# A change to a kernel

A Trainium2 kernel in raw Bass. Each change is traced through the code before it is run; then its result is given, and at the end why.

## The inputs

From the reference program:

~~~python
D_MODEL = 1024
BATCH = 1
SEQ = 512
DEPTH = 2
HEAD_DIM = 64
GM_GROUPS = 4
GM_CHUNK = 128
GM_WIDTH = GM_GROUPS * HEAD_DIM
DA_HEADS = 4
DA_QK_DIM = HEAD_DIM // 2
DA_V_DIM = HEAD_DIM
DA_QK_WIDTH = DA_HEADS * 2 * DA_QK_DIM
DA_WIDTH = DA_HEADS * DA_V_DIM
NSA_HEADS = 8
NSA_KV_GROUPS = 2
NSA_WIDTH = NSA_HEADS * HEAD_DIM
NSA_KV_WIDTH = NSA_KV_GROUPS * HEAD_DIM
CMP_LEN = 32
CMP_STRIDE = 16
CMP_HIDDEN = 256
SLC_LEN = 64
SLC_TOPK = 16
WIN = 512
FORCE_BONUS = 1000.0
Q_BLOCK = 128
SLC_Q_BLOCK = 64
D_FF = 2816
ROPE_THETA = 10000.0
EPS = 1e-6
N_MOD = 9
D_MIX = GM_WIDTH + DA_WIDTH + NSA_WIDTH
IN_WIDTHS = (GM_WIDTH, GM_WIDTH,
             DA_QK_WIDTH, DA_QK_WIDTH, DA_WIDTH,
             NSA_WIDTH, NSA_KV_WIDTH, NSA_KV_WIDTH, NSA_KV_WIDTH,
             NSA_KV_WIDTH, NSA_KV_WIDTH, NSA_KV_WIDTH, 3 * NSA_HEADS)
D_IN = 2 * GM_WIDTH + 2 * DA_QK_WIDTH + DA_WIDTH + NSA_WIDTH + 6 * NSA_KV_WIDTH + 3 * NSA_HEADS
DEPTH_2 = 1
D_MIX_2 = D_MODEL
def setup_inputs(seed=0):
    out = dict(first_inputs(seed))
    for name, value in second_inputs(seed + 1).items():
        if name != "x":
            out[name + "_2"] = value
    return out
def setup_inputs(seed=0):
    import zlib
    import numpy as np
    out = dict(_drawn_inputs(seed))
    spreads = {}
    factors = {'gm_ln_g': 5.217, 'da_lambda': 8.0, 'da_sub_g': 4.984, 'nsa_cmp_pe': 28.253}
    for name, (base, spread) in spreads.items():
        noise = np.random.default_rng([zlib.crc32(name.encode()), seed]).standard_normal(out[name].shape)
        drawn = base * np.exp(spread * noise) if base else spread * noise
        out[name] = __import__('jax').numpy.asarray(drawn.astype(out[name].dtype))
    for name, factor in factors.items():
        out[name] = (out[name] * factor).astype(out[name].dtype)
    return out
~~~

## The kernel

This version passes the check below. Parts that the changes do not touch are left out, as marked.

~~~python
import math
from contextlib import ExitStack
import numpy as np
import concourse.bass as bass
from concourse import mybir
F32 = mybir.dt.float32
U32 = mybir.dt.uint32
F32R = mybir.dt.float32r
BF16 = mybir.dt.bfloat16
ALU = mybir.AluOpType
ACT = mybir.ActivationFunctionType
X = mybir.AxisListType.X
P = 128
D = 1024
S = 512
L = 2
KD = D // P
TT = S // P
# ... lines 19 to 25 left out
ALPHA = 2 ** 0.25
# ... lines 27 to 30 left out
C_IDENT, C_ONES, C_BLK, C_MASK, C_ROTD, C_ROTN = 0, 128, 256, 384, 512, 640
# ... lines 32 to 45 left out
    def add(self, ins):
        ins.then_inc(self.sem, 1)
        self.n += 1
# ... lines 49 to 58 left out
def semaphores(nc, ctx, names, stage):
    sems = {}
# ... lines 61 to 63 left out
        sems[n] = own if many else own[0]
# ... lines 65 to 69 left out
class Handover:
    def __init__(self):
        self.before, self.now = None, None
    def take(self, nc, stage, names):
        ctx = ExitStack()
        self.now = (ctx, semaphores(nc, ctx, names, stage))
        return self.now[1]
# ... lines 77 to 82 left out
        self.before = self.now
# ... lines 84 to 99 left out
        M = T.sems.take(nc, "first", "lc_c lc_silu lc_const lc_x*2 lc_par m_row*8 m_dot m_ch m_pre n_sq n_sum n_root n_rstd "
                                "w_in*4 w_hi w_lo")
# ... lines 102 to 177 left out
S_SEMS = "w_in*2 w_hi w_lo w_mm "
Q_SEMS = "n_sq n_acc n_sum n_root n_rstd "
class Stream:
    def __init__(self, nc, T, M, first):
        self.nc, self.T, self.M, self.first = nc, T, M, first
# ... lines 183 to 191 left out
            pe.sem_inc(self.M["w_mm"], 4)
# ... lines 193 to 197 left out
    def round(self, act, i, j):
        act.wait_ge(self.M["w_in"][j % 2], i * 32 + 16 * (j // 2) + 16)
        act.wait_ge(self.M["w_mm"], i * 4 + j + 1)
        self.nc.scalar.activation(self.T.whi[:, j % 4], self.T.wraw[:, j % 2], ACT.Copy).then_inc(self.M["w_hi"], 1)
# ... lines 202 to 229 left out
def keep_busy(nc, T, pe, out, n, width=S):
    for _ in range(n):
        nc.tensor.matmul(out[:, 0:width], T.const[:, C_IDENT:C_IDENT + P], T.const[:, 0:width], start=True, stop=True,
                         skip_group_check=True)
class Sums:
    def __init__(self, nc, T, M, acc, sq, ps):
        self.nc, self.T, self.M, self.acc, self.sq, self.ps = nc, T, M, acc, sq, ps
# ... lines 237 to 242 left out
    def add(self, pool, o):
        pool.wait_ge(self.M["n_sq"], o + 1)
        if o >= 2:
            pool.wait_ge(self.M["n_acc"], o - 1)
        self.nc.gpsimd.tensor_tensor(self.acc, self.acc, self.sq[:, o % 2], ALU.add).then_inc(self.M["n_acc"], 1)
# ... lines 248 to 253 left out
    def root(self, act):
        act.wait_ge(self.M["n_sum"], 1)
        self.nc.scalar.activation(self.T.root[:, :], self.ps[:, 0:TT], ACT.Sqrt, bias=self.T.eps[:, 0:1]).then_inc(self.M["n_root"], 1)
    def rstd(self, dve):
        dve.wait_ge(self.M["n_root"], 1)
        widen(self.nc, self.T, dve, self.M["n_rstd"])
    def spread(self, pe):
        spread(self.nc, self.T, pe, self.M["n_rstd"], self.T.psN)
def token_sums(nc, T, out, x, first, last):
    for t in range(TT):
        mm = nc.tensor.matmul(out[:, t:t + 1], x[:, t * P:(t + 1) * P], T.const[:, C_ONES:C_ONES + 1],
                              start=first and t == 0, stop=last and t == TT - 1, skip_group_check=True)
    return mm
def widen(nc, T, dve, sem):
    nc.vector.reciprocal(T.inv[:, :], T.root[:, :]).then_inc(sem, 1)
    dve.wait_ge(sem, 1)
    wide = T.wide[:, :].rearrange("p (t m) -> p t m", t=TT)
    for a in range(2):
        nc.vector.tensor_copy(wide[:, 2 * a:2 * a + 2], T.inv[:, 2 * a:2 * a + 2].unsqueeze(2).to_broadcast([P, 2, P])
                              ).then_inc(sem, 1)
def spread(nc, T, pe, sem, out):
    for t in range(TT):
        pe.wait_ge(sem, t // 2 + 2)
        mm = nc.tensor.matmul(out[:, t * P:(t + 1) * P], T.wide[:, t * P:(t + 1) * P], T.const[:, C_IDENT:C_IDENT + P],
                              start=True, stop=True, skip_group_check=True)
    return mm
N_SEMS = "n_u n_hi n_lo "
def norm_split(nc, T, M, u, hi, lo, gain, shift, act=None, dve=None):
# ... lines 282 to 300 left out
        nc.vector.tensor_tensor(lo[:, k], x[:, k], hi[:, k].bitcast(F32), ALU.subtract).then_inc(M["x_lo"], 1)
# ... lines 302 to 305 left out
def ffn(nc, T, layer, which):
# ... lines 307 to 311 left out
    EARLY = 0 if which else 7
# ... lines 313 to 317 left out
    with ExitStack() as ctx:
        M = T.sems.take(nc, f"ffn{which}", FFN_SEMS)
        sb = lambda n, s, t=F32: ctx.enter_context(nc.sbuf_tensor(n + T.tag + str(which), s, t))
# ... lines 321 to 329 left out
        c3.enter_context(nc.sbuf_tensor("f_hold" + T.tag + str(which), [P, 2 * (KF - KL), S], F32R))
        sg = sb("f_sg", [P, 2, S])
# ... lines 332 to 340 left out
        psD = ctx.enter_context(nc.psum_tensor("f_psD" + T.tag + str(which), [P, 2, S], F32))
        W = Stream(nc, T, M, layer * LAYER_T + (FFN_T + PROJ_T + OUT_T if which else 0))
# ... lines 343 to 510 left out
def proj_mix(nc, T, layer):
    with ExitStack() as ctx:
        M = T.sems.take(nc, "proj_mix", N_SEMS + S_SEMS + "n_h p_rope p_wt p_tmm p_tout z_act z_dve "
                                "r_w r_rot r_t1 r_rope r_ch r_var r_root r_tri r_vn r_gelu r_sq r_sg r_y r_sig "
                                "c_w1 c_pe c_zero c_mm1 c_silu c_turn c_hid c_mm2 c_k c_rot")
        sb = lambda n, s, t=F32: ctx.enter_context(nc.sbuf_tensor(n + T.tag, s, t))
# ... lines 517 to 520 left out
        st = sb("r_st", [P, 3, 16])
# ... lines 522 to 532 left out
        W = Stream(nc, T, M, layer * LAYER_T + FFN_T)
        psZ = ctx.enter_context(nc.psum_tensor("p_psZ" + T.tag, [P, 2, S], F32))
        psT = ctx.enter_context(nc.psum_tensor("p_psT" + T.tag, [P, 2, S], F32))
# ... lines 536 to 549 left out
        with nc.Block() as block:
# ... lines 551 to 727 left out
            def _(dve):
# ... lines 729 to 748 left out
                for t in range(TT):
                    for c, (c0, cn) in enumerate(chunks):
                        dve.wait_ge(M["p_tmm"], 2 * t + c + 1)
                        nc.vector.tensor_copy(T.tok[:, t, c0:c0 + cn], psT[:, c, 0:cn]).then_inc(M["p_tout"], 1)
# ... lines 753 to 773 left out
                nc.vector.tensor_scalar(st[:, 1], st[:, 1], 1.0 / HD, EPS, ALU.mult, ALU.add).then_inc(M["r_var"], 1)
# ... lines 775 to 819 left out
        T.sems.leave()
def soft_attention(nc, T):
# ... lines 822 to 826 left out
    SLOTS, LAG = 4, 3
# ... lines 828 to 840 left out
    with ExitStack() as ctx:
        M = T.sems.take(nc, "soft_attention", "a_s a_nm a_e a_rc a_pr a_ch a_t a_te a_td a_pv a_o "
                                "a_cs a_cm a_ce a_cp a_ct a_cte a_gate b_sq b_sum b_mean b_root b_wide b_mm b_y")
        sb = lambda n, s: ctx.enter_context(nc.sbuf_tensor(n + T.tag, s, F32))
# ... lines 845 to 854 left out
        root = sb("a_root", [P, 16])
        rstd = sb("a_rstd", [P, 16])
# ... lines 857 to 860 left out
        psS = ctx.enter_context(nc.psum_tensor("a_psS" + T.tag, [P, 2, 2, S], F32))
        psT = ctx.enter_context(nc.psum_tensor("a_psT" + T.tag, [P, 2, S], F32))
        psO = ctx.enter_context(nc.psum_tensor("a_psO" + T.tag, [P, S], F32))
# ... lines 864 to 867 left out
        with nc.Block() as block:
            @block.sync
            def _(sp):
                T.sems.zero_before(sp)
# ... lines 872 to 980 left out
            def _(act):
                def exps(g):
# ... lines 983 to 986 left out
                    for h in range(2):
# ... lines 988 to 990 left out
                        nc.scalar.activation(pb[:, g % SLOTS, h, 0:n], psS[:, g % 2, h, 0:n], ACT.Exp,
                                             bias=nm[:, g % SLOTS, h:h + 1], scale=1.0,
                                             accum_out=total).then_inc(M["a_e"], 1)
                def take_turned(g):
# ... lines 995 to 999 left out
                    nc.scalar.activation(PT[:, v % 2, s, 0, 0:i + 1, :].rearrange("p k q -> p (k q)"),
                                         psT[:, n % 2, 0:(i + 1) * P], ACT.Copy).then_inc(M["a_te"], 1)
                for g in range(G + LAG):
# ... lines 1003 to 1011 left out
                    if u == 5 and 1 - DA_TILES <= t <= 0:
                        n = t + DA_TILES - 1
                        act.wait_ge(M["a_o"], n + 1)
                        nc.scalar.activation(sq[:, n], oT[:, n], ACT.Square).then_inc(M["b_sq"], 1)
                    if t == 1 and u == 0:
                        act.wait_ge(M["b_mean"], 1)
                        nc.scalar.activation(root[:, :], root[:, :], ACT.Sqrt, bias=T.eps[:, 0:1]).then_inc(M["b_root"], 1)
# ... lines 1019 to 1033 left out
            def _(dve):
# ... lines 1035 to 1048 left out
                def weights(g):
# ... lines 1050 to 1060 left out
                    else:
                        nc.vector.reciprocal(rc[:, q], sm[:, q]).then_inc(M["a_rc"], 1)
                def take_turned(g):
# ... lines 1064 to 1068 left out
                    nc.vector.tensor_copy(PT[:, v % 2, s, 1, 0:i + 1, :].rearrange("p k q -> p (k q)"),
                                          psT[:, n % 2, 0:(i + 1) * P]).then_inc(M["a_td"], 1)
                def cmp_maxima(t):
# ... lines 1072 to 1082 left out
                    nc.vector.tensor_tensor(csv, csv, top, ALU.subtract).then_inc(M["a_cm"], 1)
# ... lines 1084 to 1095 left out
                def out(t):
                    dve.wait_ge(M["a_pv"], TT * (t + 1))
                    to = oT[:, t] if t < DA_TILES else T.y[:, 4 + t - DA_TILES]
                    nc.vector.tensor_copy(to, psO[:, :]).then_inc(M["a_o"], 1)
                def da_mean():
# ... lines 1101 to 1103 left out
                    nc.vector.tensor_tensor(root[:, :], root[:, :], inv[:, :], ALU.mult).then_inc(M["b_mean"], 1)
# ... lines 1105 to 1138 left out
        T.sems.leave()
def out_proj(nc, T, at):
    with ExitStack() as ctx:
        M = T.sems.take(nc, "out_proj", S_SEMS + Q_SEMS + "x_hi x_lo o_res o_pre")
        yh = ctx.enter_context(nc.sbuf_tensor("o_yh" + T.tag, [P, KD, S], F32R))
        yl = ctx.enter_context(nc.sbuf_tensor("o_yl" + T.tag, [P, KD, S], F32R))
        acc = ctx.enter_context(nc.sbuf_tensor("o_acc" + T.tag, [P, S], F32))
        sq = ctx.enter_context(nc.sbuf_tensor("o_sq" + T.tag, [P, 2, S], F32))
        pre = ctx.enter_context(nc.sbuf_tensor("o_pre" + T.tag, [P, 16], F32))
        W = Stream(nc, T, M, at)
        ps = ctx.enter_context(nc.psum_tensor("o_ps" + T.tag, [P, 4, S], F32))
        Q = Sums(nc, T, M, acc[:, :], sq, T.psN)
        with nc.Block() as block:
            @block.sync
            def _(sp):
                T.sems.zero_before(sp)
# ... lines 1155 to 1160 left out
            def _(act):
                W.ahead(act=act)
                for k in range(KD):
                    nc.scalar.activation(yh[:, k], T.y[:, k], ACT.Copy).then_inc(M["x_hi"], 1)
                W.round(act, 0, 3)
                nc.scalar.activation(pre[:, 0:1], T.eps[:, 0:1], ACT.Sqrt).then_inc(M["o_pre"], 1)
# ... lines 1167 to 1183 left out
            def _(pe):
# ... lines 1185 to 1187 left out
                for n in range(2, OUT_T):
                    if n >= 4:
                        pe.wait_ge(M["o_res"], n - 3)
# ... lines 1191 to 1195 left out
            def _(dve):
                split(nc, M, T.y, yh, yl, dve)
                for o in range(KD):
                    dve.wait_ge(M["w_mm"], o + 5)
                    xt = T.xT[:, o]
                    nc.vector.scalar_tensor_tensor(xt, ps[:, o % 4], T.mod[:, o + 40:o + 41], xt, ALU.mult,
                                                   ALU.add).then_inc(M["o_res"], 1)
                Q.rstd(dve)
        T.sems.leave()
Z_TILES = ("G0", "G1", "A0", "A1", "Q0", "K0", "PI0", "PI1", "Q1", "K1", "CH0", "CH1", "GC0", "GC1", "GB0", "GB1")
BY_DVE = ("A0", "A1", "GC0", "GC1", "GB0", "GB1")
MIX_T = 16 + KD
def second_mix(nc, T):
    NZ2 = len(Z_TILES)
# ... lines 1210 to 1217 left out
    for s in range(NZ2):
# ... lines 1219 to 1224 left out
    widths = [P * (i + 1) for i in range(TT)]
    starts = [sum(widths[:i]) for i in range(TT)]
    with ExitStack() as ctx:
# ... lines 1228 to 1234 stand in the diff
        y = sb("m_y", [P, KD, S])
        wt = sb("m_wt", [P, KD, 256])
        tok = sb("m_tok", [P, TT, 256])
        qk = sb("m_qk", [P, 4, S])
        sg = sb("m_sg", [P, 2, S])
        chs = sb("m_chs", [P, 2, S])
        stay = sb("k_stay", [P, 2, sum(widths)])
        take = sb("k_take", [P, 2, sum(widths)])
# ... lines 1243 to 1249 left out
        diag = sb("v_diagb", [P, 2, W31 - TAPS, P])
# ... lines 1251 to 1253 left out
        psZ = ctx.enter_context(nc.psum_tensor("m_psZ", [P, 2, S], F32))
        psS = ctx.enter_context(nc.psum_tensor("k_psS", [P, 2, S], F32))
        psT = ctx.enter_context(nc.psum_tensor("k_psT", [P, 2, S], F32))
        psO = ctx.enter_context(nc.psum_tensor("k_psO", [P, S], F32))
# ... lines 1258 to 1263 stand in the diff
        ident = T.const[:, C_IDENT:C_IDENT + P]
        ones = T.const[:, C_ONES:C_ONES + P]
        c256 = T.const[:, C_BLK256:C_BLK256 + P]
        outs = [psZ[:, 0], psZ[:, 1], psS[:, 0], psS[:, 1]]
# ... lines 1268 to 1275 left out
        with nc.Block() as block:
            @block.sync
            def _(sp):
                T.sems.zero_before(sp)
# ... lines 1280 to 1289 left out
            def _(pe):
# ... lines 1291 to 1342 left out
                for s in range(NZ2 + 1):
# ... lines 1344 to 1368 left out
                    if s == 14:
                        pe.wait_ge(M["v_conv"], 2 * TAPS + 2)
                        pe.wait_ge(M["v_dc"], 4)
                        for a in range(2):
                            mm = nc.tensor.matmul(psD[:, :], c256, h[:, a], start=a == 0, stop=a == 1)
                        mm.then_inc(M["v_mu"], 1)
                    if s == NZ2:
                        pe.wait_ge(M["v_sq"], 2)
                        for a in range(2):
                            mm = nc.tensor.matmul(psD[:, :], c256, sg[:, a], start=a == 0, stop=a == 1)
# ... lines 1379 to 1382 left out
                W.pair(pe, psZ, xh, xl, M["x_lo"], NZ2, KD, ORDER)
                pe.wait_ge(M["k_sig"], 2 * U)
                for o in range(2, KD):
                    if o >= 4:
# ... lines 1387 to 1401 stand in the diff
                def taken_from(name, out, func=ACT.Copy):
                    if name[0] == "V":
                        act.wait_ge(M["v_tmm"], int(name[1]) + 1)
                        src = bank(name)[:, 0:256]
                    else:
                        act.wait_ge(M["w_mm"], Z_TILES.index(name) + 5)
                        src = bank(name)
                    nc.scalar.activation(out, src, func).then_inc(M["z_act"], 1)
                def odds(un):
# ... lines 1411 to 1414 left out
                    for out, sign in ((stay, -scale), (take, scale)):
                        nc.scalar.activation(out[:, hd % 2, cols], psS[:, un % 2, 0:widths[i]], ACT.Sigmoid,
                                             scale=sign).then_inc(M["k_sig"], 1)
                def take_turned(un):
# ... lines 1419 to 1422 left out
                    nc.scalar.activation(PT[:, 0:i + 1, i * P:(i + 1) * P],
                                         psT[:, un % 2, 0:(i + 1) * P].rearrange("p (k q) -> p k q", q=P),
                                         ACT.Copy).then_inc(M["k_te"], 1)
                def diags(lo, hi):
                    for n in range(lo, hi):
                        a, tap = divmod(n, W31 - TAPS)
                        w = q1[:, Q_CAW + 31 * a + TAPS + tap:Q_CAW + 31 * a + TAPS + tap + 1]
                        nc.scalar.activation(diag[:, a, tap], ident, ACT.Copy, scale=w).then_inc(M["v_diag"], 1)
                def high(k):
                    nc.scalar.activation(xh[:, k], y[:, k], ACT.Copy).then_inc(M["x_hi"], 1)
                for k in range(KD):
                    act.wait_ge(M["x_f"], k + 1)
                    nc.scalar.activation(xh[:, k], T.xT[:, k], ACT.Copy).then_inc(M["x_hi"], 1)
                W.round(act, 0, 3)
                diags(0, 2 * (W31 - TAPS))
                for s in range(2, NZ2 + 1):
# ... lines 1439 to 1456 left out
                    if s in (6, 8):
                        a = (s - 6) // 2
                        act.wait_ge(M["v_dmm"], a + 1)
                        nc.scalar.activation(sg[:, a], psD[:, :], ACT.Copy).then_inc(M["v_dc"], 1)
# ... lines 1461 to 1465 left out
                    if s == 15:
                        for a in range(2):
                            act.wait_ge(M["v_cen"], a + 1)
                            nc.scalar.activation(sg[:, a], h[:, a], ACT.Square).then_inc(M["v_sq"], 1)
                act.wait_ge(M["w_mm"], NZ2 + 4)
# ... lines 1471 to 1479 left out
                nc.scalar.activation(T.rstd[:, :], psD[:, :], ACT.Sqrt, bias=T.eps[:, 1:2]).then_inc(M["v_root"], 1)
                act.wait_ge(M["k_o"], 2)
                high(7)
                for a in range(2):
                    act.wait_ge(M["v_nrm"], a + 1)
                    nc.scalar.activation(h[:, a], h[:, a], ACT.Silu, scale=q1[:, Q_NG + a:Q_NG + a + 1],
# ... lines 1486 to 1500 stand in the diff
                for buf, pad in ((u, PADA), (pin, PADP), (sumA, PADP), (sumB, PADP)):
                    nc.gpsimd.memset(buf[:, :, 0:pad], 0.0).then_inc(M["v_pad"], 1)
                def add(out, src, a, by):
                    nc.gpsimd.tensor_tensor(out[:, a, PADP:], src[:, a, PADP:], src[:, a, PADP - by:PADP + S - by],
                                            ALU.add).then_inc(M["v_win"], 1)
                W.rest(pool, 0, 3)
                W.rest(pool, 1, 0)
                for s in range(2, NZ2 + 1):
# ... lines 1509 to 1521 left out
                for o in range(KD):
# ... lines 1523 to 1525 left out
                    if 1 <= o < KD - 1:
                        pool.wait_ge(M["o_res"], o + 1)
                        if o >= 2:
                            pool.wait_ge(M["n_acc"], o - 1)
                        nc.gpsimd.tensor_tensor(acc, acc if o >= 2 else T.xT[:, 0], T.xT[:, o],
                                                ALU.add).then_inc(M["n_acc"], 1)
            @block.vector
            def _(dve):
                link = Chain(dve, M["v_ch"])
                def low(k, n):
                    dve.wait_ge(M["x_hi"], KD + n + 1)
                    nc.vector.tensor_tensor(xl[:, k], y[:, k], xh[:, k].bitcast(F32), ALU.subtract).then_inc(M["x_lo"], 1)
                def product(name, out, other):
                    dve.wait_ge(M["w_mm"], Z_TILES.index(name) + 5)
# ... lines 1540 to 1550 left out
                def out(t):
                    dve.wait_ge(M["k_pv"], H * t + H)
                    nc.vector.tensor_copy(y[:, 6 + t], psO[:, :]).then_inc(M["k_o"], 1)
                for k in range(KD + 1):
                    if k < KD:
                        nc.vector.scalar_tensor_tensor(T.xT[:, k], T.xT[:, k], q1[:, Q_FG + k:Q_FG + k + 1],
                                                       T.psN[:, :], ALU.mult, ALU.mult).then_inc(M["x_f"], 1)
                    if k:
                        dve.wait_ge(M["x_hi"], k)
                        nc.vector.tensor_tensor(xl[:, k - 1], T.xT[:, k - 1], xh[:, k - 1].bitcast(F32),
                                                ALU.subtract).then_inc(M["x_lo"], 1)
# ... lines 1562 to 1566 left out
                for s in range(3, NZ2 + 1):
# ... lines 1568 to 1571 left out
                    if s == 13:
                        for a in range(2):
                            dve.wait_ge(M["v_dc"], a + 1)
                            dve.wait_ge(M["v_conv"], 2 * TAPS - 1 + a)
                            nc.vector.tensor_tensor(h[:, a], h[:, a], sg[:, a], ALU.add).then_inc(M["v_conv"], 1)
# ... lines 1577 to 1603 left out
                    if s == 11:
# ... lines 1605 to 1614 left out
                        for n, rows, a in parts:
                            nc.vector.tensor_tensor(pooled[rows, a, 0:16], first[rows, a], pin[rows, a, PADP:PADP + 16],
                                                    ALU.subtract).then_inc(M["v_pool"], 1)
# ... lines 1618 to 1631 left out
                    if s == 15:
                        dve.wait_ge(M["v_mu"], 1)
                        for a in range(2):
                            nc.vector.tensor_tensor(h[:, a], h[:, a], psD[:, :], ALU.subtract).then_inc(M["v_cen"], 1)
                for n, k in enumerate(ORDER[:4]):
                    low(k, n)
                dve.wait_ge(M["v_root"], 1)
                nc.vector.reciprocal(T.rstd[:, :], T.rstd[:, :]).then_inc(M["v_rcp"], 1)
                out(1)
                dve.wait_ge(M["v_rcp"], 1)
                for a in range(2):
                    nc.vector.tensor_tensor(h[:, a], h[:, a], T.rstd[:, :], ALU.mult).then_inc(M["v_nrm"], 1)
# ... lines 1644 to 1658 stand in the diff
    link.add(nc.vector.tensor_tensor(B["cand"].rearrange("p (a b) -> p a b", b=TOP),
                                     T.topv[:, 2 * n].unsqueeze(2).to_broadcast(full),
                                     T.topv[:, 2 * n + 1].unsqueeze(1).to_broadcast(full), ALU.add))
# ... lines 1662 to 1667 left out
    nc.vector.tensor_scalar(B["dif"], B["best"], B["best"][:, 0:1], None, ALU.subtract).then_inc(M["h_dif"], 1)
# ... lines 1669 to 1682 left out
    link(nc.vector.scalar_tensor_tensor(B["key"][:, 0], B["key"][:, 0], float(KEYS), B["key"][:, 1],
# ... lines 1684 to 1687 left out
    link(nc.vector.reciprocal(B["sum"], B["sum"]))
    link(nc.vector.tensor_scalar(T.gates[:, n], B["dif"], B["sum"], None, ALU.mult))
    dve.sem_inc(M["h_pick"], 1)
SLOTS_OWN = 4
def peer(nc, T):
# ... lines 1693 to 1695 left out
    LOW, TOPS, SPARE, OWN = 5, 4, 2, SLOTS_OWN
    EARLY = OWN + SPARE
    SLOT0 = 5
    TOTAL = GROUPS * TOP
    sets = ([(j, PAIR) for j in range(0, FIRST, PAIR)] + [(j, FOUR) for j in range(FIRST, TOTAL - TOP, FOUR)]
            + [(j, 1) for j in range(TOTAL - TOP, TOTAL)])
    ASETS = FIRST // PAIR
# ... lines 1703 to 1709 stand in the diff
        xh, xl, keys, q, scores_kept = T.xh, T.xl, T.keys, T.q, T.kept
        dot, wgt, diag, aid = T.dot, T.wgt, T.diag, T.aid
        rest, st, mv = T.rest, T.st, T.mv
        tmp = q
        lnp = keys[:, :, :].rearrange("p n k -> p (n k)").rearrange("p (a d) -> p a d", a=2)
        r = q[:, :, :].rearrange("p n t -> p (n t)")
        spare = T.xT[:, :, :].rearrange("p (s k) t -> p s (k t)", k=4)
        early = [T.own[:, i] for i in range(OWN)] + [spare[:, i] for i in range(SPARE)]
        late = [T.low[:, i] for i in range(LOW)] + [T.top[:, i] for i in range(TOPS)] + early
        slots = late
        slot_of = [LOW + TOPS + j % EARLY if j < FIRST else (j - FIRST) % len(late) for j in range(TOTAL)]
        turn_of = [slot_of[:j].count(s) for j, s in enumerate(slot_of)]
        user = {}
        earlier = []
# ... lines 1724 to 1733 stand in the diff
        with nc.Block() as block:
            @block.sync
            def _(sp):
                T.sems.zero_before(sp)
                W.ahead(sp=sp)
                for n in range(4, NQ2):
                    W.load(sp, n // 4, n % 4)
                    if n == 5:
                        sp.dma_start(keys[:, :, :], T.d["keys"]).then_inc(M["e_keys"], 16)
                sp.wait_ge(M["e_sc"], NQ2)
# ... lines 1744 to 1748 left out
                    sp.wait_ge(M["g_fin"], TT + c)
                    sp.dma_start(T.d["out"][TT - 1, :, c * S:(c + 1) * S], r[:, c * S:(c + 1) * S]).then_inc(M["g_out"], 16)
                sp.wait_ge(M["g_out"], 16 * (TT + 1))
# ... lines 1752 to 1757 stand in the diff
                        pool.wait_ge(M["g_mm"], earlier[j] + 1)
                    elif j < FIRST:
                        if slot_of[j] >= LOW + TOPS + OWN:
                            pool.wait_ge(M["e_x"], 2 * TT)
                            pool.wait_ge(M["x_lo"], KD)
                    else:
                        pool.wait_ge(M["w_mm"], NQ2 + 4)
# ... lines 1765 to 1767 left out
                    ).then_inc(M["g_uv"][slot_of[j]], 16)
                for n in (3, 4, 5, 6, 7):
                    W.rest(pool, n // 4, n % 4)
                for j in range(EARLY):
                    gather(j)
                for n in range(SLOT0, NQ2):
                    if n + 3 < NQ2:
                        W.rest(pool, (n + 3) // 4, (n + 3) % 4)
                    if n > SLOT0:
                        for j in range(EARLY + PAIR * (n - SLOT0 - 1), min(EARLY + PAIR * (n - SLOT0), FIRST)):
# ... lines 1778 to 1781 left out
            def _(pe):
                W.ahead(pe=pe)
                def scores(n):
                    if n == 0:
                        pe.wait_ge(M["e_keys"], 16)
                    pe.wait_ge(M["e_q"], n + 1)
                    if n >= 2:
                        pe.wait_ge(M["e_top"], n - 1)
                        pe.wait_ge(M["e_sv"], n - 1)
# ... lines 1791 to 1793 left out
                    mm.then_inc(M["e_sc"], 1)
                def turn(n):
                    t, half = divmod(n, 2)
                    pe.wait_ge(M["x_n"], 4 * half + 4)
                    if n >= 2:
                        pe.wait_ge(M["e_xo"], n - 1)
                    for k in range(4):
                        mm = nc.tensor.transpose(psX[:, half, k * P:(k + 1) * P],
                                                 T.xT[:, 4 * half + k, t * P:(t + 1) * P], ident)
                    mm.then_inc(M["e_x"], 1)
                def query(n):
                    pe.wait_ge(M["e_q"], n - 1)
                    W.times(pe, n // 4, n % 4, psQ[:, n % 2], xh, xl)
                def own_row(t):
                    if t >= 2:
# ... lines 1809 to 1815 stand in the diff
                    for k in range(size):
                        j = j0 + k
                        t = j // (PH * TOP)
                        if j % (PH * TOP) == 0:
                            own_row(t)
# ... lines 1821 to 1827 stand in the diff
                                mm.then_inc(M["g_end"], 1)
                        mm.then_inc(M["g_mm"], 1)
                for n in range(3):
                    nc.tensor.matmul(psS[:, 1], ident, T.const[:, 0:S], start=True, stop=True)
                W.pair(pe, psQ, xh, xl, M["x_lo"])
# ... lines 1833 to 1850 left out
            def _(act):
                W.ahead(act=act)
                def query(n):
                    act.wait_ge(M["w_mm"], n + 5)
                    if n >= 2:
                        act.wait_ge(M["e_sc"], n - 1)
                    nc.scalar.activation(q[:, n % 2], psQ[:, n % 2], ACT.Copy).then_inc(M["e_q"], 1)
                def keep(n):
                    act.wait_ge(M["e_top"], n + 1)
                    nc.scalar.activation(scores_kept[:, n], psS[:, n % 2, 2 * P:4 * P], ACT.Copy).then_inc(M["e_sv"], 1)
                def turned(n):
                    t, half = divmod(n, 2)
                    act.wait_ge(M["e_x"], n + 1)
                    nc.scalar.activation(xtok[:, t, half * S:(half + 1) * S], psX[:, half], ACT.Copy).then_inc(M["e_xo"], 1)
# ... lines 1865 to 1878 left out
                for k in range(KD):
                    act.wait_ge(M["x_t"], k + 1)
                    nc.scalar.activation(T.xT[:, k], tmp[:, k % 2], ACT.Identity,
                                         scale=T.q1[:, Q_L1G + k:Q_L1G + k + 1],
                                         bias=T.q1[:, Q_L1B + k:Q_L1B + k + 1]).then_inc(M["x_n"], 1)
                    act.wait_ge(M["x_n"], k + 1)
                    nc.scalar.activation(xh[:, k], T.xT[:, k], ACT.Copy).then_inc(M["x_hi"], 1)
# ... lines 1886 to 1892 left out
                for n in range(3, NQ2 + 1):
                    query(n - 1)
                    if n + 3 < NQ2:
                        W.round(act, (n + 3) // 4, (n + 3) % 4)
# ... lines 1897 to 1908 left out
                for n in range(FIRST // TOP, GROUPS):
                    if n + 2 < GROUPS:
                        exponents(n + 2)
                    for i, s in enumerate(fours(n)):
                        weights(s)
                        if i == 1 and n % PH == 0 and n >= PH:
                            act.wait_ge(M["g_st"], n // PH)
                            nc.scalar.activation(mv[:, 2:3], mv[:, 1:2], ACT.Sqrt, bias=T.eps[:, 1:2]).then_inc(M["g_rt"], 1)
# ... lines 1917 to 1923 stand in the diff
                link = Chain(dve, M["e_ch"])
                def best(n, ts, sc):
# ... lines 1926 to 1940 left out
                def fresh(n):
                    dve.wait_ge(M["e_sc"], n + 1)
                    best(n, (0, 1), [psS[:, n % 2, t * P:(t + 1) * P] for t in range(2)])
                    dve.sem_inc(M["e_top"], 1)
                def kept(u):
                    t, n = divmod(u, NQ2)
                    if u == 0:
                        dve.wait_ge(M["e_sv"], NQ2)
                    best(n, (2 + t,), [scores_kept[:, n, t * P:(t + 1) * P]])
                def dots(s):
                    j0, size = sets[s]
                    if j0 == 0:
                        dve.wait_ge(M["e_xo"], 2 * TT)
                    for k in range(size):
                        j = j0 + k
                        u = slots[slot_of[j]][:, 0:D]
                        landed(dve, j)
                        nc.vector.tensor_tensor_reduce(u, u, xtok[:, j // (PH * TOP)], 1.0, 0.0, ALU.mult, ALU.add,
# ... lines 1959 to 1966 left out
                def final(t):
                    dve.wait_ge(M["g_mm"], PH * TOP * (t + 1))
                    if t == 0:
                        dve.wait_ge(M["g_ln"], 16)
# ... lines 1971 to 1983 stand in the diff
                    link(nc.vector.tensor_tensor(r, r, lnp[:, 0], ALU.mult))
                    nc.vector.tensor_tensor(r, r, lnp[:, 1], ALU.add).then_inc(M["g_fin"], 1)
                def last_final():
# ... lines 1987 to 1995 stand in the diff
                    nc.vector.scalar_tensor_tensor(mv[:, 2:3], mv[:, 0:1], -1.0, mv[:, 3:4], ALU.mult,
                                                   ALU.mult).then_inc(M["g_row"], 1)
# ... lines 1998 to 2014 stand in the diff
                                                ALU.subtract).then_inc(M["x_lo"], 1)
                nc.vector.tensor_scalar(aid[:, :], ident, ALPHA, None, ALU.mult).then_inc(M["g_al"], 1)
# ... lines 2017 to 2040 left out
def build(nc, d):
    T = Tensors()
    T.d = d
    T.sems = Handover()
    with ExitStack() as ctx:
        sb = lambda n, s: ctx.enter_context(nc.sbuf_tensor(n, s, F32))
        T.const = sb("const", [P, C_ALL])
        T.xT = sb("xT", [P, KD, S])
        T.q1 = sb("q1", [P, Q_ALL])
        T.eps = sb("eps", [P, 16])
        T.zero = sb("zero", [P, P])
        with ExitStack() as cw:
            T.wraw = cw.enter_context(nc.sbuf_tensor("wraw", [P, 2, D], F32))
            T.whi = cw.enter_context(nc.sbuf_tensor("whi", [P, 4, D], F32R))
            T.wlo = cw.enter_context(nc.sbuf_tensor("wlo", [P, 4, D], F32R))
# ... lines 2056 to 2063 stand in the diff
                T.xtok = s2("xtok", [P, TT, D])
                T.kept = s2("e_kept", [P, 2 * PH, 2 * P])
                T.own = s2("g_own", [P, SLOTS_OWN, 2 * D])
                T.diag = s2("g_diagb", [P, 4, 4, P])
# ... lines 2068 to 2074 left out
                T.aid = s2("g_aid", [P, P])
                small = 0
                T.B = {}
                for n, shape, t in (("ti", [2, TOP], F32), ("cand", [TOP * TOP], F32), ("rest", [TOP * TOP], F32),
# ... lines 2079 to 2082 left out
                    small += -(-math.prod(shape) // 8) * 8
                T.dot = s2("g_dotb", [P, 4, 4])
                T.wgt = s2("g_wgtb", [P, 4, 4])
                T.st = s2("g_stb", [P, 2, 6])
                T.mv = s2("g_mvb", [P, 4])
                even = -(small + 56) % 64
                s2("g_even", [P, even + 64])
                small += 56 + even + 64
# ... lines 2091 to 2097 stand in the diff
    with ExitStack() as c1:
        s1 = lambda n, s: c1.enter_context(nc.sbuf_tensor(n, s, F32))
        T.crow = s1("crow", [P, D])
        T.par = s1("par", [P, P_ALL])
        T.mod = s1("mod", [P, 80])
        T.gain = s1("gain", [P, 32])
        T.raw = s1("raw", [P, 112])
        T.lam = s1("lam", [P, 16])
        first_modulation(nc, T)
        for layer in range(L):
            T.tag = str(layer)
            ffn(nc, T, layer, 0)
            with ExitStack() as c2:
                s2 = lambda n, s: c2.enter_context(nc.sbuf_tensor(n + T.tag, s, F32))
                T.z = s2("z", [P, NZ, S])
                T.tok = s2("tok", [P, TT, NTOK + 8])
                T.kcmp = s2("kcmp", [P, 64])
                T.vcmp = s2("vcmp", [64, P])
                T.maskb = c2.enter_context(nc.sbuf_tensor("maskb" + T.tag, [P, 2 * P], BF16))
# ... lines 2117 to 2132 left out
    for at, cos, sin, half in ((C_ROTD, C_COSD, C_SIND, 16), (C_ROTN, C_COSN, C_SINN, 32)):
# ... lines 2134 to 2244 left out
~~~

## The check

Each version is built for the chip and then run in the instruction-level simulator with its race detector on. The run must end, and the outputs must be finite and agree with the reference within bounds. A version can fail by a data race, a semaphore race, a deadlock, NaN or inf, wrong values, a read of memory that it has not written, or a refusal by the build. The simulator fills memory that was never written with NaN and refuses most reads of bytes that still belong to an earlier tile.

## Change 1, to the kernel above

~~~diff
--- before.py
+++ after.py
@@ -1228,7 +1228,7 @@
         M = T.sems.take(nc, "second_mix", S_SEMS + "x_f x_hi x_lo p_wt v_tmm z_act z_dve "
                                 "v_w v_pad v_diag v_ch v_conv v_dmm v_dc v_win v_pool v_mu v_cen v_sq v_var v_root v_rcp "
                                 "v_nrm v_sc v_y k_c k_s k_sig k_scan k_w k_t k_te k_pv k_o "
-                                "o_res n_acc l_mu l_cen l_sq l_sum l_root l_r")
+                                "o_first o_piv o_low o_res n_acc n_sqa l_mu l_msb l_cen l_sq l_sum l_var l_pre l_root n_rstd")
         sb = lambda n, s, t=F32: ctx.enter_context(nc.sbuf_tensor(n, s, t))
         xh = sb("m_xh", [P, KD, S], F32R)
         xl = sb("m_xl", [P, KD, S], F32R)
@@ -1258,6 +1258,8 @@
         psD = T.psN
         cp = u[:, :, PADA - PADC:]
         acc = tok[:, 0:2].rearrange("p t d -> p (t d)")
+        sqa = tok[:, 2:4].rearrange("p t d -> p (t d)")
+        colsq, colmu, mu2 = psT[:, 0, 0:TT], psT[:, 0, TT:2 * TT], T.eps[:, 12:12 + TT]
         q1 = T.q1
         W = Stream(nc, T, M, L * LAYER_T)
         h, pooled, ch = y[:, 0:2], y[:, 2:4], y[:, 4:6]
@@ -1387,15 +1389,23 @@
                         pe.wait_ge(M["o_res"], o - 3)
                     n = NZ2 + o
                     W.times(pe, n // 4, n % 4, outs[o % 4], xh, xl)
-                pe.wait_ge(M["v_root"], 1)
+                    if o == 2:
+                        pe.wait_ge(M["v_root"], 1)
+                        pe.wait_ge(M["o_first"], 1)
+                        nc.tensor.matmul(psD[:, :], ones, T.xT[:, 0], start=True, stop=True).then_inc(M["o_piv"], 1)
                 pe.wait_ge(M["n_acc"], KD - 2)
-                nc.tensor.matmul(psD[:, :], ones, acc, start=True, stop=False)
+                nc.tensor.matmul(psO[:, :], ones, acc, start=True, stop=False)
+                pe.wait_ge(M["n_sqa"], KD - 2)
+                token_sums(nc, T, colsq, sqa, True, False)
+                token_sums(nc, T, colmu, acc, False, False)
                 pe.wait_ge(M["o_res"], KD)
-                nc.tensor.matmul(psD[:, :], ones, T.xT[:, KD - 1], start=False, stop=True).then_inc(M["l_mu"], 1)
-                for k in range(KD):
-                    pe.wait_ge(M["l_sq"], k + 1)
-                    nc.tensor.matmul(psT[:, 0], ones, sg[:, k % 2], start=k == 0, stop=k == KD - 1).then_inc(M["l_sum"], 1)
-                keep_busy(nc, T, pe, psT[:, 1], 4)
+                nc.tensor.matmul(psO[:, :], ones, T.xT[:, KD - 1], start=False, stop=True).then_inc(M["l_mu"], 1)
+                token_sums(nc, T, colmu, T.xT[:, KD - 1], False, False)
+                pe.wait_ge(M["l_sq"], KD)
+                token_sums(nc, T, colsq, sg[:, (KD - 1) % 2], False, True).then_inc(M["l_sum"], 1)
+                keep_busy(nc, T, pe, psT[:, 1], 3)
+                spread(nc, T, pe, M["n_rstd"], T.psN)
+                keep_busy(nc, T, pe, psT[:, 1], 2)
             @block.scalar
             def _(act):
                 W.ahead(act=act)
@@ -1486,15 +1496,19 @@
                                          bias=q1[:, Q_NB + a:Q_NB + a + 1]).then_inc(M["v_y"], 1)
                     act.wait_ge(M["v_y"], a + 1)
                     high(a)
-                for n in range(NZ2 + 4, MIX_T + 3):
-                    W.round(act, n // 4, n % 4)
-                for k in range(KD):
-                    act.wait_ge(M["l_cen"], k + 1)
-                    if k >= 2:
-                        act.wait_ge(M["l_sum"], k - 1)
-                    nc.scalar.activation(sg[:, k % 2], T.xT[:, k], ACT.Square).then_inc(M["l_sq"], 1)
-                act.wait_ge(M["l_sum"], KD)
-                nc.scalar.activation(T.rstd[:, :], psT[:, 0], ACT.Sqrt, bias=T.eps[:, 1:2]).then_inc(M["l_root"], 1)
+                nc.scalar.activation(T.eps[:, 4:5], T.eps[:, 0:1], ACT.Sqrt).then_inc(M["l_pre"], 1)
+                for o in range(KD):
+                    n = NZ2 + 4 + o
+                    if n < MIX_T + 3:
+                        W.round(act, n // 4, n % 4)
+                    act.wait_ge(M["o_res"], o + 1)
+                    if o >= 3:
+                        act.wait_ge(M["n_sqa"], o - 2)
+                    nc.scalar.activation(sg[:, o % 2] if o else sqa, T.xT[:, o], ACT.Square).then_inc(M["l_sq"], 1)
+                act.wait_ge(M["l_mu"], 1)
+                nc.scalar.activation(T.mean[:, :], psO[:, :], ACT.Copy).then_inc(M["l_msb"], 1)
+                act.wait_ge(M["l_var"], 2)
+                nc.scalar.activation(T.root[:, :], T.root[:, :], ACT.Sqrt, bias=T.eps[:, 1:2]).then_inc(M["l_root"], 1)
             @block.gpsimd
             def _(pool):
                 W.ahead(pool=pool)
@@ -1644,15 +1658,39 @@
                 for n, k in enumerate(ORDER):
                     if n >= 4:
                         low(k, n)
-                for o in range(KD):
+                tile_mean = -float(D // P)
+                dve.wait_ge(M["w_mm"], NZ2 + 5)
+                nc.vector.scalar_tensor_tensor(T.xT[:, 0], T.xT[:, 0], ALPHA, outs[0], ALU.mult,
+                                               ALU.add).then_inc(M["o_first"], 1)
+                dve.wait_ge(M["o_piv"], 1)
+                nc.vector.scalar_tensor_tensor(T.xT[:, 0], psD[:, :], tile_mean, T.xT[:, 0], ALU.mult,
+                                               ALU.add).then_inc(M["o_res"], 1)
+                for o in range(1, KD):
+                    nc.vector.scalar_tensor_tensor(T.xT[:, o], psD[:, :], tile_mean / ALPHA, T.xT[:, o], ALU.mult,
+                                                   ALU.add).then_inc(M["o_low"], 1)
+                for o in range(1, KD):
+                    if o >= 2:
+                        dve.wait_ge(M["l_sq"], o)
+                        if o >= 3:
+                            dve.wait_ge(M["n_sqa"], o - 2)
+                        nc.vector.tensor_tensor(sqa, sqa, sg[:, (o - 1) % 2], ALU.add).then_inc(M["n_sqa"], 1)
                     dve.wait_ge(M["w_mm"], NZ2 + o + 5)
+                    dve.wait_ge(M["o_low"], o)
                     xt = T.xT[:, o]
                     nc.vector.scalar_tensor_tensor(xt, xt, ALPHA, outs[o % 4], ALU.mult, ALU.add).then_inc(M["o_res"], 1)
+                def center(k):
+                    nc.vector.tensor_tensor(T.xT[:, k], T.xT[:, k], psO[:, :], ALU.subtract).then_inc(M["l_cen"], 1)
                 dve.wait_ge(M["l_mu"], 1)
-                for k in range(KD):
-                    nc.vector.tensor_tensor(T.xT[:, k], T.xT[:, k], psD[:, :], ALU.subtract).then_inc(M["l_cen"], 1)
+                center(0)
+                dve.wait_ge(M["l_sum"], 1)
+                nc.vector.tensor_copy(mu2, colmu).then_inc(M["l_var"], 1)
+                dve.wait_ge(M["l_var"], 1)
+                link(nc.vector.tensor_tensor(mu2, mu2, mu2, ALU.mult))
+                nc.vector.tensor_tensor(T.root[:, :], colsq, mu2, ALU.subtract).then_inc(M["l_var"], 1)
+                center(1)
                 dve.wait_ge(M["l_root"], 1)
-                nc.vector.reciprocal(T.rstd[:, :], T.rstd[:, :]).then_inc(M["l_r"], 1)
+                widen(nc, T, dve, M["n_rstd"])
+                center(2)
         T.sems.leave()
 def choose(nc, T, B, link, dve, M, n):
     full = [P, TOP, TOP]
@@ -1703,7 +1741,7 @@
     CHOSEN = {9: 1, 13: 2}
     fours = lambda n: [s for s in range(ASETS, len(sets)) if sets[s][0] // TOP == n]
     with ExitStack() as ctx:
-        M = T.sems.take(nc, "peer", S_SEMS + f"x_t x_n x_hi x_lo e_keys e_q e_sc e_sv e_top e_ch e_x e_xo g_uv*{LOW + TOPS + EARLY} "
+        M = T.sems.take(nc, "peer", S_SEMS + f"x_t x_n x_hi x_lo e_keys e_q e_sc e_sv e_top e_ch e_x e_xo x_c x_cp g_uv*{LOW + TOPS + EARLY} "
                                 "g_dot g_gelu g_w g_diag g_mm g_ln g_al g_ch g_st g_cp g_rt g_fin g_out g_end g_row h_dif h_exp h_pick")
         W = Stream(nc, T, M, L * LAYER_T + MIX_T)
         B, xtok = T.B, T.xtok
@@ -1724,10 +1762,11 @@
         for j, s in enumerate(slot_of):
             earlier.append(user.get(s))
             user[s] = j
-        psF = ctx.enter_context(nc.psum_tensor("g_psF", [P, 2, 2, S], F32))
+        psF = ctx.enter_context(nc.psum_tensor("g_psF", [P, 3, S], F32))
         psQ = ctx.enter_context(nc.psum_tensor("e_psQ", [P, 2, S], F32))
         psS = ctx.enter_context(nc.psum_tensor("e_psS", [P, 2, S], F32))
-        psX = psF[:, 1]
+        banks = ((T.psN[:, :], psF[:, 0]), (psF[:, 1], psF[:, 2]))
+        psX = psF[:, 1:3]
         ident = T.const[:, C_IDENT:C_IDENT + P]
         def landed(eng, j):
             eng.wait_ge(M["g_uv"][slot_of[j]], 16 * turn_of[j] + 16)
@@ -1752,6 +1791,8 @@
             @block.gpsimd
             def _(pool):
                 W.ahead(pool=pool)
+                for k in range(4, KD):
+                    nc.gpsimd.tensor_tensor(T.xT[:, k], T.xT[:, k], T.mean[:, :], ALU.subtract).then_inc(M["x_cp"], 1)
                 def gather(j):
                     pool.wait_ge(M["h_pick"], j // TOP + 1)
                     if earlier[j] is not None:
@@ -1809,7 +1850,7 @@
                         pe.wait_ge(M["g_cp"], t - 1)
                     pe.wait_ge(M["e_xo"], 2 * TT)
                     for c in range(2):
-                        nc.tensor.matmul(psF[:, t % 2, c], aid[:, :], xtok[:, t, c * S:(c + 1) * S], start=True,
+                        nc.tensor.matmul(banks[t % 2][c], aid[:, :], xtok[:, t, c * S:(c + 1) * S], start=True,
                                          stop=False, skip_group_check=True)
                 def experts(s):
                     j0, size = sets[s]
@@ -1821,7 +1862,7 @@
                         landed(pe, j)
                         pe.wait_ge(M["g_diag"], j + 1)
                         for c in range(2):
-                            mm = nc.tensor.matmul(psF[:, t % 2, c], diag[:, s % 4, k],
+                            mm = nc.tensor.matmul(banks[t % 2][c], diag[:, s % 4, k],
                                                   slots[slot_of[j]][:, D + c * S:D + (c + 1) * S], start=False,
                                                   stop=j % (PH * TOP) == PH * TOP - 1, skip_group_check=True)
                             if j == TOTAL - 1 and c == 0:
@@ -1917,7 +1958,7 @@
                 act.wait_ge(M["g_st"], TT)
                 nc.scalar.activation(mv[:, 2:3], mv[:, 1:2], ACT.Sqrt, bias=T.eps[:, 1:2]).then_inc(M["g_rt"], 1)
                 act.wait_ge(M["g_row"], 1)
-                nc.scalar.activation(r[:, S:2 * S], psF[:, (TT - 1) % 2, 1], ACT.Identity, bias=mv[:, 2:3],
+                nc.scalar.activation(r[:, S:2 * S], banks[(TT - 1) % 2][1], ACT.Identity, bias=mv[:, 2:3],
                                      scale=mv[:, 3:4]).then_inc(M["g_row"], 1)
             @block.vector
             def _(dve):
@@ -1971,13 +2012,13 @@
                     else:
                         dve.wait_ge(M["g_out"], 16 * t)
                     for c in range(2):
-                        link.add(nc.vector.bn_stats(st[:, c], psF[:, t % 2, c]))
+                        link.add(nc.vector.bn_stats(st[:, c], banks[t % 2][c]))
                     link.wait()
                     nc.vector.bn_aggr(mv[:, 0:2], st[:, :, :]).then_inc(M["g_st"], 1)
                     dve.wait_ge(M["g_rt"], t + 1)
                     link(nc.vector.reciprocal(mv[:, 3:4], mv[:, 2:3]))
                     for c in range(2):
-                        nc.vector.tensor_scalar(r[:, c * S:(c + 1) * S], psF[:, t % 2, c], mv[:, 0:1], mv[:, 3:4],
+                        nc.vector.tensor_scalar(r[:, c * S:(c + 1) * S], banks[t % 2][c], mv[:, 0:1], mv[:, 3:4],
                                                 ALU.subtract, ALU.mult).then_inc(M["g_ch"], 1)
                     dve.wait_ge(M["g_ch"], 2 * t + 2)
                     dve.sem_inc(M["g_cp"], 1)
@@ -1987,9 +2028,9 @@
                     t = TT - 1
                     dve.wait_ge(M["g_out"], 16 * t)
                     dve.wait_ge(M["g_end"], 1)
-                    link.add(nc.vector.bn_stats(st[:, 0], psF[:, t % 2, 0]))
+                    link.add(nc.vector.bn_stats(st[:, 0], banks[t % 2][0]))
                     dve.wait_ge(M["g_mm"], TOTAL)
-                    link(nc.vector.bn_stats(st[:, 1], psF[:, t % 2, 1]))
+                    link(nc.vector.bn_stats(st[:, 1], banks[t % 2][1]))
                     nc.vector.bn_aggr(mv[:, 0:2], st[:, :, :]).then_inc(M["g_st"], 1)
                     dve.wait_ge(M["g_rt"], t + 1)
                     link(nc.vector.reciprocal(mv[:, 3:4], mv[:, 2:3]))
@@ -1998,17 +2039,23 @@
                     for c in range(2):
                         half = r[:, c * S:(c + 1) * S]
                         if c == 0:
-                            link(nc.vector.tensor_scalar(half, psF[:, t % 2, 0], mv[:, 0:1], mv[:, 3:4],
+                            link(nc.vector.tensor_scalar(half, banks[t % 2][0], mv[:, 0:1], mv[:, 3:4],
                                                          ALU.subtract, ALU.mult))
                         else:
                             dve.wait_ge(M["g_row"], 2)
                         link(nc.vector.tensor_tensor(half, half, lnp[:, 0, c * S:(c + 1) * S], ALU.mult))
                         nc.vector.tensor_tensor(half, half, lnp[:, 1, c * S:(c + 1) * S], ALU.add).then_inc(M["g_fin"], 1)
                 for k in range(KD + 1):
+                    if k == 1:
+                        nc.vector.tensor_tensor(T.xT[:, 3], T.xT[:, 3], T.mean[:, :], ALU.subtract).then_inc(M["x_c"], 1)
                     if k < KD:
                         if k >= 2:
                             dve.wait_ge(M["x_n"], k - 1)
-                        nc.vector.tensor_tensor(tmp[:, k % 2], T.xT[:, k], T.rstd[:, :], ALU.mult).then_inc(M["x_t"], 1)
+                        if k == 3:
+                            dve.wait_ge(M["x_c"], 1)
+                        if k >= 4:
+                            dve.wait_ge(M["x_cp"], k - 3)
+                        nc.vector.tensor_tensor(tmp[:, k % 2], T.xT[:, k], T.psN[:, :], ALU.mult).then_inc(M["x_t"], 1)
                     if k:
                         dve.wait_ge(M["x_hi"], k)
                         nc.vector.tensor_tensor(xl[:, k - 1], T.xT[:, k - 1], xh[:, k - 1].bitcast(F32),
@@ -2056,8 +2103,9 @@
             T.rstd = cw.enter_context(nc.sbuf_tensor("rstd", [P, S], F32))
             T.wide = T.rstd
             T.root, T.inv = T.eps[:, 4:8], T.eps[:, 8:12]
-            T.psN = cw.enter_context(nc.psum_tensor("psN", [P, S], F32))
+            T.psN = ctx.enter_context(nc.psum_tensor("psN", [P, S], F32))
             first_block(nc, T)
+            T.mean = cw.enter_context(nc.sbuf_tensor("mean", [P, S], F32))
             second_mix(nc, T)
             with ExitStack() as c2:
                 s2 = lambda n, s, t=F32: c2.enter_context(nc.sbuf_tensor(n, s, t))
@@ -2091,7 +2139,7 @@
                 T.xh = s2("e_xh", [P, KD, S], F32R)
                 T.xl = s2("e_xl", [P, KD, S], F32R)
         T.low = sb("g_low", [P, 5, 2 * D])
-        sb("g_hold", [P, S + TT * D + 4096 + SLOTS_OWN * 2 * D + 2048 + 2048 + 1024 + 3072 + 256 + 128 + small])
+        sb("g_hold", [P, 2 * S + TT * D + 4096 + SLOTS_OWN * 2 * D + 2048 + 2048 + 1024 + 3072 + 256 + 128 + small])
         T.top = sb("g_top", [P, 4, 2 * D])
         peer(nc, T)
 def first_block(nc, T):
~~~

### Trace

1. The diff, in order.
 - second_mix semaphores: drops l_r; adds o_first, o_piv, o_low, n_sqa, l_msb, l_var, l_pre, n_rstd.
 - Aliases: sqa = tok[:, 2:4], colsq/colmu in psT bank 0, mu2 = eps 12:16.
 - PE tail: a pivot matmul into psD, the mean into psO, token sums into psT, then spread into psN.
 - ACT tail: l_pre, rounds interleaved with squares, T.mean copied from psO, a square root of T.root.
 - DVE tail: pivot subtraction, square sums, three centred tiles, variance, widen.
 - peer: x_c and x_cp; psF has 3 banks and `banks` adds T.psN; Pool centres xT 4..7, DVE centres xT 3; psN is the multiplier.
 - build: psN moves to ctx, T.mean is added, g_hold grows by S.

2. PSUM space. second_mix has psZ 2, psS 2, psT 2, psO 1, psN 1 = 8 banks. peer has psF 3, psQ 2, psS 2, psN 1 = 8. Both fit exactly.

3. SBUF aliasing. g_low is 5*2048 = 10240 words, and wraw+whi+wlo is 2048+4096+4096 = 10240. g_hold then begins on rstd; mean adds 512 words before xtok, and `2 * S` matches it. T.top (8192 words) therefore still starts on xh and xl. The shift of 512 words keeps the 64-word alignment. Growth is 2 KiB; C_ALL, Q_ALL and part of small are unprinted, so no total can be formed.

4. Pivot algebra. The old code used ones @ x directly as the mean, so ones holds 1/D. psD = sum(xT0)/D, and times -D/P = -8 it is minus the mean of tile 0. Tile 0 gets it directly; the others get it over ALPHA before the multiply by ALPHA. The same amount leaves each of the eight tiles, which the layer norm ignores. The subtraction also keeps E[x²]-mean² from cancelling badly.

5. Pivot order. PE issues it after o = 2, behind `v_root` (ACT has read psD) and `o_first`. o_first needs w_mm 21, met by the pair's tile 0. The o_low instructions read psD after o_piv. `dve.wait_ge(M["o_low"], o)` reaches 7, so all psD reads end before n_rstd lets spread write psN.

6. Does the loop deadlock?
 - ACT o=0: round 20 waits w_mm 21, then o_res 1, which needs o_piv, which needs tile 18. The old round loop also began at 20, so rounds through 19 lie earlier.
 - PE o=4 waits o_res 1, behind a pivot already issued.
 - DVE o=3 waits l_sq 3 and n_sqa 1. ACT o=2 gives l_sq 3 after o_res 3, given by DVE o=2.
 - ACT o=3 waits n_sqa 1, given at DVE o=2. PE o=7 needs round 23, made at ACT o=3.
 - Last trip: DVE o=7 waits l_sq 7, and ACT o=7 waits o_res 8 and n_sqa 5. There is no round 27, as before.
 No cycle appears among printed waits.

7. Square buffers. Tile o goes to sg[o%2]; tile o-2 was consumed when n_sqa reached o-2, exactly the wait. sqa receives tile 0 from ACT, then tiles 1..6 in six adds; tile 7 goes to PE from sg[1]. PE waits n_sqa 6 and l_sq 8. acc holds tiles 0..6 and tile 7 is added separately. All eight tiles enter both sums once.

8. Is tok free when sqa is written? ACT waits o_res 1, which on DVE follows `out(1)`, hence k_pv 2H. The value products that read tok are over.

9. psT accumulation. `start=first and t == 0` clears the bits of bank 0. Columns 1..3 and the four of colmu find them clear, so their first write overwrites and later ones add; no other start falls in that bank. The Trainium skill's PSUM page states this clearing over the whole bank and the disjoint-column idiom. keep_busy is in psT[:, 1], another bank. Former psT readers are over, since n_sqa follows l_sq from later ACT work.

10. copy colmu, wait l_var 1, link the square, then root = colsq - mu2: at most one PSUM input each. ACT waits l_var 2, DVE waits l_root, and widen gives n_rstd 1, 2, 3 against spread's 2, 2, 3, 3. T.wide shares T.rstd, whose v_nrm readers are earlier. l_pre writes eps 4, before the eight squares that DVE's l_sum wait stands on, on ACT's FIFO queue.

11. psO. PE writes it after n_acc 6, which follows o_res 7 and so out(1). Then ACT's `nc.scalar.activation(T.mean[:, :], psO[:, :], ACT.Copy)` and DVE's `center(0)` both wait only l_mu 1. Can they read the bank together? Yes: no line orders ACT's copy against center(0). Both only read psO, so no values are exposed to a write race in the byte sense. The Trainium skill's PSUM page, however, says two engines reading one bank and quadrant at once collide on silicon. Whether the simulator counts a read against a read is not shown; this stays open as the main risk. peer's keep orders its read behind e_top, so printed code gives no example of such a pair passing.

12. center writes xT 0..2: Pool's reads ended with n_acc, the squares with n_sqa, the pivot read with o_piv. PE still reads only xT[7].

13. peer centring. Tiles 0..2 were centred before; tile 3 under x_c, awaited at k=3; Pool gives x_cp 1..4 for tiles 4..7, and k=4..7 wait 1..4. Pool's operands are all SBUF. T.mean was written by ACT and psN by PE in the preceding block. These cross the stage boundary with no printed wait in peer, as rstd and the mod values do; the boundary's own lines are left out.

14. psN as an expert bank. own_row waits `e_xo` 2*TT, which needs x_n 8 and so x_t 8: every DVE read of psN is over. psX = psF[:, 1:3] is the t=1 pair, guarded by the same wait. The final, last_final and ACT tail uses all go through banks, and index to the same pair. Each DVE instruction has one PSUM operand.

15. Weighing. Counts, aliases, waits and arithmetic close. The riskiest new access is psO read by ACT and DVE together; its contents are fixed by l_mu before either read, and no writer follows in this block. It would fail only under a detector that counts reads against reads. Next is the uncounted SBUF total. The forecast is a pass, with B as the chief alternative.

Verdict before the run: it passes the check (chance of passing: 62 in 100).

### Result

The version failed with a data race.

~~~text
PsumBankConflict: PSUM bank conflict (core 0): Activation READ(k_psO) and the earlier DVE READ(k_psO) both use PSUM bank 7, partitions 0-31, and nothing orders them: the earlier instruction is DVE instruction #1645 and engine Activation is only synchronized with DVE instructions through #1644.
Prior Instruction I-15530 : DVE TensorTensor wait:S[second_mix_l_mu]>=1 out=[dt.float32@xT_set:[[4096, 128], [1, 512]]] in=[dt.float32@xT_set:[[4096, 128], [1, 512]], dt.float32@k_psO_set:[[512, 128], [1, 512]]] op=AluOpType.subtract  update:S[second_mix_l_cen]++1
Current Instruction I-15119 : ACT Activation wait:S[second_mix_l_mu]>=1 out=[dt.float32@mean_set:[[512, 128], [1, 512]]] in=[dt.float32@k_psO_set:[[512, 128], [1, 512]], 0, 1, 0] func=ActivationFunctionType.Copy  update:S[second_mix_l_msb]++1
~~~

## Trying a fix

Step 11 found it. DVE #1645 is `center(0)`, Activation I-15119 the copy into `T.mean`; both wait only `l_mu` 1 and read `k_psO` in bank 7. DVE must await the copy's increment of `l_msb`, which no printed line awaits; the later centrings follow on DVE.

~~~diff
--- before.py
+++ after.py
@@ -1681,5 +1681,5 @@
                 def center(k):
                     nc.vector.tensor_tensor(T.xT[:, k], T.xT[:, k], psO[:, :], ALU.subtract).then_inc(M["l_cen"], 1)
-                dve.wait_ge(M["l_mu"], 1)
+                dve.wait_ge(M["l_msb"], 1)
                 center(0)
                 dve.wait_ge(M["l_sum"], 1)
~~~

The copy itself waits `l_mu` 1, so `l_msb` 1 puts DVE after both PE's mean and ACT's read, and covers all three centrings. No cycle arises: the copy needs the eight squares and `l_mu`, all fed by work that DVE has issued before this wait. No space or count changes. The remaining risk is a second fault that this one hid: the uncounted SBUF total was already built, so stage-boundary accesses to `T.mean` and `T.psN` in peer or numeric bounds weigh most. Chance of passing: 83 in 100.

The patched version passed the check.

The run confirms that waiting for `l_msb` orders the copy before all three centrings, and that no further fault showed in this check; the patched version was not run on a chip. The patch cures the fault: both reads of `psO` stay, one behind the other. It gives up any overlap of ACT's copy with `center(0)`. For the other order, ACT waiting for `l_cen` 1 before its copy would not be enough: `center(1)` reads `psO` after `l_sum` and DVE's own work, and nothing would order it against the copy. ACT would have to wait for `l_cen` 2; `center(2)` already stands behind `l_root`, which follows the copy on ACT. That order is untested.

## Why change 1 failed

The rule is that two engines' accesses to one PSUM bank and quadrant must be ordered, reads included; the Trainium skill's PSUM page states it. Before the change the mean stood in `psD` and DVE alone read it after `l_mu`, so its queue kept those reads apart.

A chip would be exposed too: that page reports `PSUM_COLLISION` and mostly wrong data when a ScalarE read and a VectorE read overlap on one bank and quadrant. Whether these two would overlap in time was not measured.

The trace in hindsight. Step 11 found the unordered pair and cited the bank rule, then left the case open because "Whether the simulator counts a read against a read is not shown", and step 15 forecast a pass. The check runs with the race detector on, and the PSUM page that the step cites includes reads against reads. Two unordered reads of one bank and quadrant should therefore have been forecast as a data race.

Step 10's account of `l_pre` holds: this ACT write to eps column 4 precedes ACT's eight squares, the last of which brings `l_sq` to 8, needed for `l_sum`. The trace named no second fault, and the patched version showed none.

To carry over. When a change gives a PSUM result a second reader on another engine, look for the wait that orders each read of its bank and quadrant on one engine against each access on the other. Two that nothing orders are a bank conflict, even if both only read.
